# A change to a kernel

A Trainium2 kernel in raw Bass. Each change is traced through the code before it is run; then its result is given, and at the end why.

## The inputs

From the reference program:

~~~python
D_MODEL = 2048
BATCH = 1
SEQ = 1024
DEPTH = 1
CHUNK = 64
D_MIX = D_MODEL
EPS = 1e-6
A_WIDTH = D_MIX // 4
A_GROUPS = 4
A_GDIM = A_WIDTH // A_GROUPS
A_BLOCK = 128
B_HEAD_DIM = 64
B_HEADS = (D_MIX // 2) // B_HEAD_DIM
B_KV_HEADS = 4
B_GQA = B_HEADS // B_KV_HEADS
B_WIDTH = B_HEADS * B_HEAD_DIM
B_KV_WIDTH = B_KV_HEADS * B_HEAD_DIM
WINDOW = 128
WIN_CHUNKS = WINDOW // CHUNK
BAND = WIN_CHUNKS * CHUNK
C_WIDTH = D_MIX - A_WIDTH - B_WIDTH
POOL_SIZES = (2, 4, 8, 16)
C_GROUPS = 4
C_GDIM = C_WIDTH // C_GROUPS
REL_BUCKETS = 32
REL_MAX_DIST = 128
IN_SIZES = (A_WIDTH, A_WIDTH, A_WIDTH,
            B_WIDTH, B_KV_WIDTH, B_KV_WIDTH, B_WIDTH,
            C_WIDTH, C_WIDTH)
D_IN = A_WIDTH * 3 + B_WIDTH * 2 + B_KV_WIDTH * 2 + C_WIDTH * 2
kernel_name = "hybrid_gmlp_swa_pool_streaming_encoder"
_drawn_inputs = setup_inputs
def setup_inputs(seed: int = 0) -> dict:
    key = jax.random.key(seed)
    ks = jax.random.split(key, 13)
    f32 = jnp.float32
    n = lambda k, shape: jax.random.normal(k, shape, dtype=f32)
    return {
        "x": n(ks[0], (BATCH, SEQ, D_MODEL)),
        "norm_g": 1.0 + 0.1 * n(ks[1], (DEPTH, D_MODEL)),
        "w_in": n(ks[2], (DEPTH, D_MODEL, D_IN)) * D_MODEL ** -0.5,
        "a_ln_g": 1.0 + 0.1 * n(ks[3], (DEPTH, A_WIDTH)),
        "a_ln_b": 0.1 * n(ks[4], (DEPTH, A_WIDTH)),
        "a_w_s": n(ks[5], (DEPTH, A_GROUPS, A_BLOCK, A_BLOCK)) * A_BLOCK ** -0.5,
        "a_b_s": 1.0 + 0.1 * n(ks[6], (DEPTH, A_GROUPS, A_BLOCK)),
        "b_sinks": n(ks[7], (DEPTH, B_HEADS)),
        "rel_bias": 0.5 * n(ks[8], (REL_BUCKETS, B_HEADS)),
        "c_w_pool": n(ks[9], (DEPTH, C_GROUPS, C_GDIM, C_GDIM)) * C_GDIM ** -0.5,
        "c_scale": 1.0 + 0.1 * n(ks[10], (DEPTH, C_WIDTH)),
        "w_out": n(ks[11], (DEPTH, D_MIX, D_MODEL)) * D_MIX ** -0.5,
        "final_g": 1.0 + 0.1 * n(ks[12], (D_MODEL,)),
    }
def setup_inputs(seed=0):
    import zlib
    import numpy as np
    out = dict(_drawn_inputs(seed))
    spreads = {}
    factors = {'a_ln_g': 3.791,
     'a_ln_b': 3.707,
     'a_b_s': 2.991,
     'b_sinks': 33.159,
     'rel_bias': 3.246,
     'c_scale': 2.752}
    for name, (base, spread) in spreads.items():
        noise = np.random.default_rng([zlib.crc32(name.encode()), seed]).standard_normal(out[name].shape)
        drawn = base * np.exp(spread * noise) if base else spread * noise
        out[name] = __import__('jax').numpy.asarray(drawn.astype(out[name].dtype))
    for name, factor in factors.items():
        out[name] = (out[name] * factor).astype(out[name].dtype)
    return out
~~~

## The kernel

This version passes the check below. Parts that the changes do not touch are left out, as marked.

~~~python
import math
from contextlib import ExitStack
import numpy as np
import concourse.bass as bass
from concourse import mybir
ALU = mybir.AluOpType
ACT = mybir.ActivationFunctionType
AX = mybir.AxisListType
F32 = mybir.dt.float32
F32R = mybir.dt.float32r
P = 128
SEQ, D = 1024, 2048
HALVES = 2
HS = SEQ // HALVES
ST = HS // P
KT = D // P
CHUNK = 64
HEADS, KV_HEADS, DH = 16, 4, 64
EPS = 1e-6
REL_BUCKETS, REL_MAX_DIST = 32, 128
REL = 192
# ... lines 22 to 27 stand in the diff
GATES = 20
T_TILES = 34
M_A, M_C = 8, 12
def t_index(g):
    return g if g < G_V else g - G_Q + 2
# ... lines 33 to 36 left out
        return 8 + g - G_UA
    return 16 + (g - G_C) // 2
def is_t(g):
# ... lines 40 to 45 stand in the diff
          c_scale, final_g, out):
    table = nc.dram_tensor("rel_table", [CHUNK, HEADS, REL], F32).ap()
    with ExitStack() as ctx:
        def sb(name, shape, dt=F32):
            return ctx.enter_context(nc.sbuf_tensor(name, shape, dt))
        def psum(name):
            return ctx.enter_context(nc.psum_tensor(name, [P, 512], F32))
        def sem(name):
            return ctx.enter_context(nc.semaphore(name))
        op_hi = sb("op_hi", [P, KT, HS], F32R)
        op_lo = sb("op_lo", [P, KT, HS], F32R)
        mix = sb("mix", [P, KT, HS])
        raw = sb("raw", [P, 2, GW])
# ... lines 59 to 65 stand in the diff
        v_prev = sb("v_prev", [P, ST, KV_HEADS * DH])
        probs = sb("probs", [P, 528])
        probs_t = sb("probs_t", [P, 528])
        q_t = sb("q_t", [P, 528])
        pre = sb("pre", [P, 528])
# ... lines 71 to 73 left out
        ln_g_sb = sb("ln_g_sb", [P, 512])
        ln_b_sb = sb("ln_b_sb", [P, 512])
        w_s_sb = sb("w_s_sb", [P, 4, P])
        b_s_sb = sb("b_s_sb", [P, 4, P])
        sink_sb = sb("sink_sb", [P, HEADS])
        rel_sb = sb("rel_sb", [REL_BUCKETS, HEADS])
        one_hot_sb = sb("one_hot_sb", [REL_BUCKETS, REL])
        table_sb = sb("table_sb", [HEADS, REL])
        bias = sb("bias", [P, HEADS, P])
        inv_sb = sb("inv_sb", [P, 4, HIST])
        w_pool_sb = sb("w_pool_sb", [P, 4, P])
        c_scale_sb = sb("c_scale_sb", [P, 4])
        final_g_sb = sb("final_g_sb", [P, D])
# ... lines 87 to 90 left out
        eps_sb = sb("eps_sb", [P, 1])
        root_row = sb("root_row", [P, 4])
        rstd_col = sb("rstd_col", [P, 4])
# ... lines 94 to 102 left out
        ssq = sb("ssq", [P, ST, 4])
        ssq_sum = sb("ssq_sum", [P, ST])
        root_y = sb("root_y", [P, ST])
        rstd_y = sb("rstd_y", [P, ST])
        residual = [probs, probs_t, q_t, aux]
        T = [psum(f"t_bank{i}") for i in range(2)]
        N = [psum(f"n_bank{i}") for i in range(4)]
# ... lines 110 to 119 stand in the diff
        m_hi_done, m_lo_done = sem("m_hi_done"), sem("m_lo_done")
        consts_loaded, consts_set = sem("consts_loaded"), sem("consts_set")
        table_done, table_copied, table_stored, bias_loaded = (sem("table_done"), sem("table_copied"),
                                                               sem("table_stored"), sem("bias_loaded"))
        stats_done, root_done, rstd_done = sem("stats_done"), sem("root_done"), sem("rstd_done")
        t_evac, v_evac, v_saved, va_evac = sem("t_evac"), sem("v_evac"), sem("v_saved"), sem("va_evac")
        v_ready = sem("v_ready")
        ln_var, ln_root, ln_done = sem("ln_var"), sem("ln_root"), sem("ln_done")
        s_ready, shifted, exp_done, p_ready = sem("s_ready"), sem("shifted"), sem("exp_done"), sem("p_ready")
        pt_ready, pt_evac, o_ready, o_evac = sem("pt_ready"), sem("pt_evac"), sem("o_ready"), sem("o_evac")
# ... lines 130 to 170 stand in the diff
                            sp.wait_ge(m_lo_done, KT * (half + 1))
                        else:
                            sp.wait_ge(y_evac, ST * n)
                        for st in range(ST):
# ... lines 175 to 191 stand in the diff
        def _(pool):
            settled = [0]
            def settle(ins):
                settled[0] += 1
                ins.then_inc(pool_settled, 1)
                pool.wait_ge(pool_settled, settled[0])
            pool.memset(ones[:], 1.0).then_inc(consts_set, 1)
            pool.memset(eps_sb[:], EPS).then_inc(consts_set, 1)
# ... lines 200 to 238 stand in the diff
                        sc.wait_ge(ssq_done, n)
                    sc.activation(act[:, 0:512], mix[:, 4 * st + c, :], ACT.Square,
                                  accum_out=ssq[:, st, c:c + 1]).then_inc(ssq_done, 1)
# ... lines 242 to 265 stand in the diff
                else:
                    sc.wait_ge(group_done, GROUPS * half + G_OUT)
# ... lines 268 to 308 stand in the diff
                    if g >= 1 and is_gate(g - 1):
                        n = GATES * half + gate_index(g - 1)
                        sc.wait_ge(t_evac, T_TILES * half + t_index(g - 1) + 1)
# ... lines 312 to 318 stand in the diff
                    n = g - 1 - SLOT_PT
                    if 0 <= n < PIECES:
# ... lines 321 to 326 left out
                    if 0 <= n < PIECES:
                        m = PIECES * half + n
                        sc.wait_ge(shifted, 2 * m + 2)
                        sc.activation(sink_e[:], sink_d[:], ACT.Exp).then_inc(exp_done, 1)
                        sc.activation(probs[:, 0:512], probs[:, 0:512], ACT.Exp).then_inc(exp_done, 1)
                    if g == G_OUT - 1:
                        for kt in range(KT - 1):
# ... lines 334 to 349 stand in the diff
            def settle(ins):
# ... lines 351 to 362 stand in the diff
                ve.wait_ge(x_hi_done, KT * half + kt + 1)
                ve.scalar_tensor_tensor(out=op_lo[:, kt, :], in0=src, scalar=norm_g_sb[:, kt:kt + 1],
                                        in1=op_hi[:, kt, :].bitcast(F32), op0=ALU.mult, op1=ALU.subtract
                                        ).then_inc(x_lo_done, 1)
# ... lines 367 to 408 left out
            def layer_norm(st):
                view = mix[:, M_A:M_A + 4, P * st:P * st + P]
                settle(ve.tensor_scalar(view, view, mean_var[:, st, 0:1], rstd_ln[:, st:st + 1],
                                        ALU.subtract, ALU.mult))
                settle(ve.tensor_tensor(view, view, ln_g_sb[:].rearrange("p (j d) -> p j d", j=4), ALU.mult))
                ve.tensor_tensor(view, view, ln_b_sb[:].rearrange("p (j d) -> p j d", j=4), ALU.add
                                 ).then_inc(ln_done, 1)
            def pool_means(half, j):
# ... lines 417 to 426 left out
                if half == 0:
                    settle(last)
                    settle(ve.tensor_tensor(head_sum[:], src[:, HIST:2 * HIST], inv_sb[:, j, :], ALU.mult))
# ... lines 430 to 481 stand in the diff
                        ve.wait_ge(rstd_done, 2 * half + 2)
                        for pair in range(2):
                            take(half, pair, k_t[:, pair, CHUNK:CHUNK + HS])
# ... lines 485 to 492 left out
                    if g == G_Q:
                        for st in range(ST):
                            ve.wait_ge(va_evac, ST * half + st + 1)
                            for_stats = mix[:, M_A:M_A + 4, P * st:P * st + P]
                            settle(ve.bn_stats(bn[:, st, :], for_stats))
                            last = ve.bn_aggr(mean_var[:, st, :], bn[:, st, :])
                            if st < ST - 1:
# ... lines 500 to 509 stand in the diff
                            m = PIECES * half + (h - G_Q)
                            if m >= 1:
# ... lines 512 to 528 left out
                    n = g - 1 - SLOT_PV
                    if 0 <= n < PIECES:
# ... lines 531 to 549 stand in the diff
                            ve.wait_ge(sgu_ready, 4 * half + j + 1)
                            settle(ve.tensor_tensor(
                                aux[:, 0:HS].rearrange("p (b i) -> p b i", b=4),
# ... lines 553 to 570 left out
                    if g == G_OUT - 1:
                        for kt in range(KT - 1):
# ... lines 573 to 587 stand in the diff
                return part[:, slot, at:at + n]
            def three(psum_out, stat, mov, first, last):
                pe.matmul(psum_out, stat[0], mov[0], start=first, stop=False)
# ... lines 591 to 605 stand in the diff
                    mm = three(bank[:], (w_tile(w_hi, G % 2, at, P), w_tile(w_lo, G % 2, at, P)),
# ... lines 607 to 627 stand in the diff
                    pe.wait_ge(y_evac, ST * 3 + st + 1)
                if g == G_VA:
                    pe.wait_ge(v_evac, ST * half + st + 1)
# ... lines 631 to 637 stand in the diff
                pe.wait_ge(t_evac, T_TILES * half + t_index(G_Q + 2 * i) + 1)
                if n == 0:
                    pe.wait_ge(va_evac, ST * (half + 1))
# ... lines 641 to 664 left out
            def values(half, n):
# ... lines 666 to 671 left out
                for tl in range(2):
                    st = 2 * tp + tl
                    for a in range(2):
                        kv = 2 * (i // 4) + a
                        d, at = slice(64 * kv, 64 * kv + 64), (2 * a + tl) * P
                        for c, vals in enumerate((v_prev, v)):
                            mm = pe.matmul(O_bank[64 * a:64 * a + 64, P * tl + 64 * c:P * tl + 64 * c + 64],
# ... lines 679 to 700 stand in the diff
                        pe.matmul(E[0][:], ones[:], rstd_row[:], start=True, stop=True)
                        for st in range(ST):
                            mm = pe.matmul(E[1][:, st:st + 1], rstd_row[:, P * st:P * st + P], ones[:, 0:1],
# ... lines 704 to 737 left out
    def rows(m, at, width):
        part = m[:, at:at + width].reshape(KT, P, width).transpose(1, 0, 2)
        n = GW // width
        return part.reshape(P, KT // n, GW).transpose(1, 0, 2)
# ... lines 742 to 756 left out
def kernel(x, norm_g, w_in, a_ln_g, a_ln_b, a_w_s, a_b_s, b_sinks, rel_bias, c_w_pool, c_scale, w_out, final_g):
    import concourse.bacc as bacc
    from concourse.bass_utils import run_bass_kernel_spmd
    (x, norm_g, w_in, a_ln_g, a_ln_b, a_w_s, a_b_s, b_sinks, rel_bias, c_w_pool, c_scale, w_out, final_g) = (
        np.asarray(a) for a in (x, norm_g, w_in, a_ln_g, a_ln_b, a_w_s, a_b_s, b_sinks, rel_bias, c_w_pool,
                                c_scale, w_out, final_g))
    heads = np.array([h for i in range(8) for h in tile_heads(i)])
    one_hot = (t5_bucket(np.arange(REL) - 127)[None, :] == np.arange(REL_BUCKETS)[:, None]).astype(np.float32)
    counts = np.array([[1.0 / min(t + 1, window) for t in range(HIST)] for window in POOLS], np.float32)
    arrays = {
# ... lines 767 to 776 left out
        "inv_count": counts.reshape(1, 4 * HIST),
        "w_pool": c_w_pool[0].transpose(1, 0, 2).reshape(P, 4 * P),
        "c_scale": c_scale[0].reshape(4, P).T,
# ... lines 780 to 786 stand in the diff
    build(nc, *args, out)
    r = run_bass_kernel_spmd(nc, [arrays], core_ids=[0])
    return r.results[0]["out_dram"].reshape(1, SEQ, D)
~~~

## The check

Each version is built for the chip and then run in the instruction-level simulator with its race detector on. The run must end, and the outputs must be finite and agree with the reference within bounds. A version can fail by a data race, a semaphore race, a deadlock, NaN or inf, wrong values, a read of memory that it has not written, or a refusal by the build. The simulator fills memory that was never written with NaN and refuses most reads of bytes that still belong to an earlier tile.

## Change 1, to the kernel above

~~~diff
--- before.py
+++ after.py
@@ -22,6 +22,10 @@
 POOLS = (2, 4, 8, 16)
 HIST = 16
 G_K, G_V, G_VA, G_Q, G_UA, G_GA, G_C, G_OUT, GROUPS = 0, 2, 4, 8, 24, 28, 32, 40, 56
+G_LAST = GROUPS - 4
+TOTAL = 2 * GROUPS + 4
+N_OUTPUTS = 6
+G_LN = G_Q + 4
 GW = 2048
 PIECES = 16
 SLOT_S, SLOT_PT, SLOT_PV = 9, 10, 11
@@ -40,6 +44,23 @@
     return g < G_V or G_Q <= g < G_OUT
 def is_gate(g):
     return (G_Q <= g < G_UA and g % 2 == 1) or G_UA <= g < G_C or (G_C <= g < G_OUT and g % 2 == 1)
+def split_index(G, sub):
+    return 2 * sub + G if G < 2 else 2 * G + sub
+def wait_loaded(eng, raw_loaded, first_loaded, G, sub):
+    if G < 2:
+        eng.wait_ge(first_loaded[2 * G + sub], 16)
+    else:
+        eng.wait_ge(raw_loaded[G % 2], 16 * (G // 2))
+def wait_output(eng, bank_done, group_done, half, u, st):
+    end = (G_VA, G_Q, G_OUT + 4, G_OUT + 8, G_OUT + 12, GROUPS)[u]
+    if half == 1 and u == N_OUTPUTS - 1:
+        last, end = (1, end) if st < 2 else (3, end + 4)
+    else:
+        last = ST - 1
+    if st == last:
+        eng.wait_ge(group_done, GROUPS * half + end)
+    else:
+        eng.wait_ge(bank_done[st], N_OUTPUTS * half + u + 1)
 def tile_heads(i):
     return 8 * (i // 4) + i % 4, 8 * (i // 4) + 4 + i % 4
 def build(nc, x, x_t, w, norm_g, ln_g, ln_b, w_s, b_s, sinks, rel_bias, one_hot, inv_count, w_pool,
@@ -59,7 +80,7 @@
         w_hi = sb("w_hi", [P, 2, GW], F32R)
         w_lo = sb("w_lo", [P, 2, GW], F32R)
         x_raw = sb("x_raw", [P, 2, HS])
-        x_sq = sb("x_sq", [P, HS])
+        x_sq = sb("x_sq", [P, 2, HS])
         rstd_row = sb("rstd_row", [P, HS])
         k_t = sb("k_t", [P, 2, CHUNK + HS])
         v = sb("v", [P, ST, KV_HEADS * DH])
@@ -110,10 +131,12 @@
         E = [psum(f"e_bank{i}") for i in range(2)]
         S_bank, PT_bank, O_bank = (N[0], N[3]), N[1], N[2]
         raw_loaded = [sem(f"raw_loaded{i}") for i in range(2)]
+        first_loaded = [sem(f"first_loaded{i}") for i in range(4)]
         hi_done, lo_done, group_done = sem("hi_done"), sem("lo_done"), sem("group_done")
         norm_g_loaded = sem("norm_g_loaded")
-        x_loaded = [sem(f"x_loaded{i}") for i in range(KT // 4)]
-        x_raw_loaded = sem("x_raw_loaded")
+        x_loaded = [sem(f"x_loaded{i}") for i in range(KT // 2)]
+        x_raw_loaded = [sem(f"x_raw_loaded{i}") for i in range(2)]
+        bank_done = [sem(f"bank_done{i}") for i in range(ST)]
         x_hi_done, x_lo_done, x_sq_done, x_acc_done = (sem("x_hi_done"), sem("x_lo_done"), sem("x_sq_done"),
                                                        sem("x_acc_done"))
         x_read = sem("x_read")
@@ -130,41 +153,65 @@
         gate_fn, gate_used = sem("gate_fn"), sem("gate_used")
         sgu_ready, pool_in, pool_ready = sem("sgu_ready"), sem("pool_in"), sem("pool_ready")
         res_loaded = [sem(f"res_loaded{i}") for i in range(ST)]
-        y_evac, ssq_done, ssq_summed, y_root, y_normed, y_stored = (sem("y_evac"), sem("ssq_done"), sem("ssq_summed"), sem("y_root"),
+        y_evac, y_scaled, y_inverted, ssq_done, ssq_summed, y_root, y_normed, y_stored = (sem("y_evac"), sem("y_scaled"), sem("y_inverted"), sem("ssq_done"), sem("ssq_summed"), sem("y_root"),
                                                         sem("y_normed"), sem("y_stored"))
         dve_settled, act_settled, pool_settled = sem("dve_settled"), sem("act_settled"), sem("pool_settled")
         block = ctx.enter_context(nc.Block())
         @block.sync
         def _(sp):
             def store(sp, half, st):
-                sp.wait_ge(y_normed, ST * half + st + 1)
+                if half == 0:
+                    sp.wait_ge(y_normed, st + 1)
+                else:
+                    sp.wait_ge(y_normed, ST + 2 * st + 2)
+                    sp.wait_ge(y_scaled, st + 1)
                 s0 = HS * half + P * st
                 sp.dma_start(out[s0:s0 + P, :], mix[:, 4 * st:4 * st + 4, :].rearrange("p c d -> p (c d)")
                              ).then_inc(y_stored, 16)
             def load_group(G):
-                if G >= 2:
-                    sp.wait_ge(lo_done, 2 * (G - 1))
-                sp.dma_start(raw[:, G % 2, :], w[G % GROUPS]).then_inc(raw_loaded[G % 2], 16)
+                sp.wait_ge(lo_done, max(2 * (G - 1), 4))
+                g = G % GROUPS if G < 2 * GROUPS else G % GROUPS + G_LAST
+                sp.dma_start(raw[:, G % 2, :], w[g]).then_inc(raw_loaded[G % 2], 16)
+            def load_first(G, sub):
+                sp.dma_start(raw[:, G, 1024 * sub:1024 * sub + 1024], w[G, :, 1024 * sub:1024 * sub + 1024]
+                             ).then_inc(first_loaded[2 * G + sub], 16)
+            def load_x(a):
+                sp.dma_start(mix[:, 2 * a:2 * a + 2, :].rearrange("p k s -> p (k s)"),
+                             x_t[0, a // 2, :, 1024 * (a % 2):1024 * (a % 2) + 1024]).then_inc(x_loaded[a], 16)
             sp.dma_start(norm_g_sb[:], norm_g).then_inc(norm_g_loaded, 16)
+            load_first(0, 0)
             for a in range(KT // 4):
-                sp.dma_start(mix[:, 4 * a:4 * a + 4, :].rearrange("p k s -> p (k s)"),
-                             x_t[0, a]).then_inc(x_loaded[a], 16)
-                if a < 2:
-                    load_group(a)
-            sp.wait_ge(table_copied, 1)
-            sp.dma_start(table.rearrange("q h r -> h q r"),
-                         table_sb[:].unsqueeze(1).broadcast_to([HEADS, CHUNK, REL])).then_inc(table_stored, 16)
-            sp.wait_ge(table_stored, 16)
-            for q0, q1, s0, s1, at in ((0, 64, 0, 64, 127), (0, 64, 64, 128, 63), (64, 128, 0, 128, 63)):
-                sp.dma_start(bias[q0:q1, :, s0:s1],
-                             bass.AP(table.tensor, at, [[HEADS * REL - 1, CHUNK], [REL, HEADS], [1, s1 - s0]])
-                             ).then_inc(bias_loaded, 16)
+                load_x(a)
+            load_first(1, 0)
+            for a in range(KT // 4, KT // 2):
+                load_x(a)
+            load_first(0, 1)
+            load_first(1, 1)
+            def rows(a, n):
+                return bass.AP(a.tensor, 0, [[0, P], [1, n]])
+            for dst, src in ((rel_sb[:], rel_bias), (one_hot_sb[:], one_hot), (sink_sb[:], rows(sinks, HEADS)),
+                             (ln_g_sb[:], rows(ln_g, 512)), (ln_b_sb[:], rows(ln_b, 512)),
+                             (w_s_sb[:].rearrange("p g i -> p (g i)"), w_s),
+                             (b_s_sb[:].rearrange("p g i -> p (g i)"), rows(b_s, 512)),
+                             (inv_sb[:].rearrange("p g i -> p (g i)"), rows(inv_count, 4 * HIST)),
+                             (w_pool_sb[:].rearrange("p g i -> p (g i)"), w_pool), (c_scale_sb[:], c_scale),
+                             (final_g_sb[:], rows(final_g, D))):
+                sp.dma_start(dst, src).then_inc(consts_loaded, 16)
             for half in range(HALVES):
-                for g in range(GROUPS):
+                for g in range(GROUPS + 4 * half):
                     G = GROUPS * half + g
-                    if G + 2 < GROUPS * HALVES:
+                    if G + 2 < TOTAL:
                         load_group(G + 2)
-                    if g >= G_OUT and g % 4 == 1:
+                    if half == 0 and g == 2:
+                        sp.wait_ge(table_copied, 1)
+                        sp.dma_start(table.rearrange("q h r -> h q r"),
+                                     table_sb[:].unsqueeze(1).broadcast_to([HEADS, CHUNK, REL])).then_inc(table_stored, 16)
+                        sp.wait_ge(table_stored, 16)
+                        for q0, q1, s0, s1, at in ((0, 64, 0, 64, 127), (0, 64, 64, 128, 63), (64, 128, 0, 128, 63)):
+                            sp.dma_start(bias[q0:q1, :, s0:s1],
+                                         bass.AP(table.tensor, at, [[HEADS * REL - 1, CHUNK], [REL, HEADS], [1, s1 - s0]])
+                                         ).then_inc(bias_loaded, 16)
+                    if G_OUT <= g < GROUPS and g % 4 == 1:
                         c = (g - G_OUT) // 4
                         n = 4 * half + c
                         if c == 0:
@@ -175,17 +222,19 @@
                             s0 = HS * half + P * st
                             sp.dma_start(residual[st][:, 0:512], x[s0:s0 + P, 512 * c:512 * c + 512]
                                          ).then_inc(res_loaded[st], 16)
-                    if half == 0 and g >= G_OUT + 12:
-                        for a in range(2 * (g - G_OUT - 12), 2 * (g - G_OUT - 12) + 2):
-                            if a >= 1:
-                                sp.wait_ge(x_lo_done, KT + 2 * a)
-                                sp.wait_ge(x_sq_done, KT + 2 * a)
-                            sp.dma_start(x_raw[:].rearrange("p k s -> p (k s)"),
-                                         x_t[1, a // 2, :, 1024 * (a % 2):1024 * (a % 2) + 1024]
-                                         ).then_inc(x_raw_loaded, 16)
+                    if half == 0 and g >= G_LAST:
+                        for kt in range(4 * (g - G_LAST), 4 * (g - G_LAST) + 4):
+                            if kt >= 2:
+                                sp.wait_ge(x_lo_done, KT + kt - 1)
+                                sp.wait_ge(x_sq_done, KT + kt - 1)
+                            sp.dma_start(x_raw[:, kt % 2, :], x_t[1, kt // 4, :, HS * (kt % 4):HS * (kt % 4) + HS]
+                                         ).then_inc(x_raw_loaded[kt % 2], 16)
                     if half == 1 and 1 <= g <= ST:
                         store(sp, 0, g - 1)
-            for st in range(ST):
+                    if half == 1 and g == GROUPS + 1:
+                        for st in range(2):
+                            store(sp, 1, st)
+            for st in range(2, ST):
                 store(sp, 1, st)
             sp.wait_ge(y_stored, 16 * ST * HALVES)
         @block.gpsimd
@@ -200,39 +249,16 @@
             settle(pool.memset(ident[:], 0.0))
             pool.affine_select(out=ident[:], in_=ident[:], compare_op=ALU.not_equal, fill=1.0, base=0,
                                pattern=[[-1, P]], channel_multiplier=1).then_inc(consts_set, 1)
-            def rows(a, n):
-                return bass.AP(a.tensor, 0, [[0, P], [1, n]])
-            for dst, src in ((rel_sb[:], rel_bias), (one_hot_sb[:], one_hot), (sink_sb[:], rows(sinks, HEADS)),
-                             (ln_g_sb[:], rows(ln_g, 512)), (ln_b_sb[:], rows(ln_b, 512)),
-                             (w_s_sb[:].rearrange("p g i -> p (g i)"), w_s),
-                             (b_s_sb[:].rearrange("p g i -> p (g i)"), rows(b_s, 512)),
-                             (inv_sb[:].rearrange("p g i -> p (g i)"), rows(inv_count, 4 * HIST)),
-                             (w_pool_sb[:].rearrange("p g i -> p (g i)"), w_pool), (c_scale_sb[:], c_scale),
-                             (final_g_sb[:], rows(final_g, D))):
-                pool.dma_start(dst, src).then_inc(consts_loaded, 16)
             for half in range(HALVES):
-                for kt in range(KT):
-                    n = KT * half + kt
-                    if half == 0:
-                        pool.wait_ge(x_loaded[kt // 4], 16)
-                        src = mix[:, kt, :]
-                    else:
-                        pool.wait_ge(x_raw_loaded, 16 * (kt // 2 + 1))
-                        src = x_raw[:, kt % 2, :]
-                    if kt == 0:
-                        if half == 1:
-                            pool.wait_ge(t_evac, T_TILES)
-                        pool.tensor_tensor(rstd_row[:], src, src, ALU.mult).then_inc(x_sq_done, 1)
-                        pool.wait_ge(x_sq_done, n + 1)
-                        continue
-                    pool.tensor_tensor(x_sq[:], src, src, ALU.mult).then_inc(x_sq_done, 1)
-                    pool.wait_ge(x_sq_done, n + 1)
-                    pool.tensor_tensor(rstd_row[:], rstd_row[:], x_sq[:], ALU.add).then_inc(x_acc_done, 1)
+                for kt in range(1, KT):
+                    pool.wait_ge(x_sq_done, KT * half + kt + 1)
+                    pool.tensor_tensor(rstd_row[:], rstd_row[:], x_sq[:, kt % 2, :], ALU.add
+                                       ).then_inc(x_acc_done, 1)
                     pool.wait_ge(x_acc_done, (KT - 1) * half + kt)
         @block.scalar
         def _(sc):
-            def square_y(half, c):
-                for st in range(ST):
+            def square_y(half, c, sts=range(ST)):
+                for st in sts:
                     n = ST * (4 * half + c) + st
                     sc.wait_ge(y_evac, n + 1)
                     if n >= 1:
@@ -242,24 +268,40 @@
             def root_of_y(half):
                 sc.wait_ge(ssq_summed, half + 1)
                 sc.activation(root_y[:], ssq_sum[:], ACT.Sqrt, bias=eps_sb[:], scale=1.0 / D
-                                     ).then_inc(y_root, 1)
-            def split_hi(G):
-                slot = G % 2
-                sc.wait_ge(raw_loaded[slot], 16 * (G // 2 + 1))
-                if G >= 2:
-                    sc.wait_ge(group_done, G - 1)
-                for s in range(2):
-                    sc.activation(w_hi[:, slot, 1024 * s:1024 * s + 1024], raw[:, slot, 1024 * s:1024 * s + 1024],
-                                  ACT.Copy).then_inc(hi_done, 1)
+                              ).then_inc(y_root, 1)
+            def finish_pair(p):
+                two = slice(2 * p, 2 * p + 2)
+                sc.wait_ge(ssq_summed, 2 + p)
+                sc.activation(root_y[:, two], ssq_sum[:, two], ACT.Sqrt, bias=eps_sb[:], scale=1.0 / D
+                              ).then_inc(y_root, 1)
+                sc.wait_ge(y_inverted, 2 + p)
+                for st in range(2 * p, 2 * p + 2):
+                    row = mix[:, 4 * st:4 * st + 2, :].rearrange("p c d -> p (c d)")
+                    sc.activation(row, row, ACT.Copy, scale=rstd_y[:, st:st + 1]).then_inc(y_scaled, 1)
+            def split_hi(G, subs=(0, 1)):
+                for sub in subs:
+                    wait_loaded(sc, raw_loaded, first_loaded, G, sub)
+                    if G >= 2:
+                        sc.wait_ge(group_done, G - 1)
+                    part = slice(1024 * sub, 1024 * sub + 1024)
+                    sc.activation(w_hi[:, G % 2, part], raw[:, G % 2, part], ACT.Copy).then_inc(hi_done, 1)
             def x_hi(half, kt):
                 src = mix[:, kt, :] if half == 0 else x_raw[:, kt % 2, :]
                 if half == 0:
-                    sc.wait_ge(x_loaded[kt // 4], 16)
+                    sc.wait_ge(x_loaded[kt // 2], 16)
                 else:
-                    sc.wait_ge(x_raw_loaded, 16 * (kt // 2 + 1))
-                    sc.wait_ge(group_done, G_OUT + 12 + kt // 4 + 1)
+                    sc.wait_ge(x_raw_loaded[kt % 2], 16 * (kt // 2 + 1))
+                    sc.wait_ge(group_done, G_LAST + kt // 4 + 1)
                 sc.activation(op_hi[:, kt, :], src, ACT.Copy, scale=norm_g_sb[:, kt:kt + 1]
                               ).then_inc(x_hi_done, 1)
+                if kt == 0:
+                    if half == 1:
+                        sc.wait_ge(t_evac, T_TILES)
+                    sc.activation(rstd_row[:], src, ACT.Square).then_inc(x_sq_done, 1)
+                else:
+                    if kt >= 3:
+                        sc.wait_ge(x_acc_done, (KT - 1) * half + kt - 2)
+                    sc.activation(x_sq[:, kt % 2, :], src, ACT.Square).then_inc(x_sq_done, 1)
             def mix_hi(half, kt):
                 if kt < 12:
                     sc.wait_ge(x_read, 3 * half + kt // 4 + 1)
@@ -268,41 +310,40 @@
                 sc.wait_ge(gate_used, GATES * (half + 1) - (1 if kt < KT - 1 else 0))
                 sc.activation(op_hi[:, kt, :], mix[:, kt, :], ACT.Copy).then_inc(m_hi_done, 1)
             sc.wait_ge(norm_g_loaded, 16)
-            for kt in range(4):
-                x_hi(0, kt)
-            split_hi(0)
-            for kt in range(4, KT):
-                x_hi(0, kt)
+            for G, sub, kts in ((0, 0, range(8)), (1, 0, range(8, KT)), (0, 1, ()), (1, 1, ())):
+                split_hi(G, (sub,))
+                for kt in kts:
+                    x_hi(0, kt)
             sc.wait_ge(consts_set, 3)
             for half in range(HALVES):
-                for g in range(GROUPS):
+                for g in range(GROUPS + 4 * half):
                     G = GROUPS * half + g
-                    if G + 1 < GROUPS * HALVES:
+                    if g == G_VA:
+                        sc.wait_ge(v_saved, half + 1)
+                        for st in range(ST):
+                            wait_output(sc, bank_done, group_done, half, 0, st)
+                            sc.activation(v[:, st, :], N[st][:, 0:256], ACT.Copy, scale=rstd_col[:, st:st + 1]
+                                          ).then_inc(v_evac, 1)
+                    if g == G_Q:
+                        if half == 1:
+                            sc.wait_ge(y_stored, 16 * ST)
+                        for st in range(ST):
+                            wait_output(sc, bank_done, group_done, half, 1, st)
+                            sc.activation(mix[:, M_A:M_A + 4, P * st:P * st + P],
+                                          N[st][:].rearrange("p (j d) -> p j d", j=4), ACT.Gelu,
+                                          scale=rstd_col[:, st:st + 1]).then_inc(va_evac, 1)
+                    if 2 <= G + 1 < TOTAL:
                         split_hi(G + 1)
                     if half == 1 and g == 0:
                         for kt in range(12, KT):
                             x_hi(1, kt)
-                    if g == 2:
+                    if g == G_V + 1:
                         sc.wait_ge(stats_done, half + 1)
                         sc.activation(rstd_row[:], E[0][:], ACT.Sqrt, bias=eps_sb[:], scale=1.0 / D
                                       ).then_inc(root_done, 1)
                         sc.activation(root_row[:], E[1][:, 0:4], ACT.Sqrt, bias=eps_sb[:], scale=1.0 / D
                                       ).then_inc(root_done, 1)
-                    if g == G_VA:
-                        sc.wait_ge(group_done, G)
-                        sc.wait_ge(rstd_done, 2 * (half + 1))
-                        sc.wait_ge(v_saved, half + 1)
-                        for st in range(ST):
-                            sc.activation(v[:, st, :], N[st][:, 0:256], ACT.Copy, scale=rstd_col[:, st:st + 1]
-                                          ).then_inc(v_evac, 1)
-                    if g == G_Q:
-                        sc.wait_ge(group_done, G)
-                        if half == 1:
-                            sc.wait_ge(y_stored, 16 * ST)
-                        for st in range(ST):
-                            sc.activation(mix[:, M_A:M_A + 4, P * st:P * st + P],
-                                          N[st][:].rearrange("p (j d) -> p j d", j=4), ACT.Gelu,
-                                          scale=rstd_col[:, st:st + 1]).then_inc(va_evac, 1)
+                    if g == G_LN - 1:
                         sc.wait_ge(ln_var, half + 1)
                         sc.activation(root_ln[:], mean_var[:, :, 1], ACT.Sqrt, bias=eps_sb[:]
                                       ).then_inc(ln_root, 1)
@@ -312,7 +353,7 @@
                         if n >= 1:
                             sc.wait_ge(gate_used, n)
                         if g - 1 < G_UA:
-                            sc.activation(act[:, 0:HS], pre[:, 0:HS], ACT.Exp, scale=-1.0).then_inc(gate_fn, 1)
+                            sc.activation(act[:, 0:HS], pre[:, 0:HS], ACT.Tanh, scale=0.5).then_inc(gate_fn, 1)
                         else:
                             sc.activation(act[:, 0:HS], pre[:, 0:HS], ACT.Gelu if g - 1 < G_GA else ACT.Silu
                                           ).then_inc(gate_fn, 1)
@@ -334,16 +375,19 @@
                             mix_hi(half, kt)
                     if g == G_OUT:
                         mix_hi(half, KT - 1)
-                    if g >= G_OUT + 4 and g % 4 == 0:
+                    if G_OUT + 4 <= g < GROUPS and g % 4 == 0:
                         square_y(half, (g - G_OUT) // 4 - 1)
                     if half == 1 and g == 0:
                         square_y(0, 3)
                         root_of_y(0)
-                    if half == 0 and g > G_OUT + 12:
-                        for kt in range(4 * (g - G_OUT - 13), 4 * (g - G_OUT - 12)):
+                    if half == 1 and g == GROUPS:
+                        square_y(1, 3, range(2))
+                        finish_pair(0)
+                    if half == 0 and g > G_LAST:
+                        for kt in range(4 * (g - G_LAST - 1), 4 * (g - G_LAST)):
                             x_hi(1, kt)
-            square_y(1, 3)
-            root_of_y(1)
+            square_y(1, 3, range(2, ST))
+            finish_pair(1)
         @block.vector
         def _(ve):
             settled = [0]
@@ -351,12 +395,11 @@
                 settled[0] += 1
                 ins.then_inc(dve_settled, 1)
                 ve.wait_ge(dve_settled, settled[0])
-            def split_lo(G):
-                slot = G % 2
-                for s in range(2):
-                    ve.wait_ge(hi_done, 2 * G + s + 1)
-                    part = slice(1024 * s, 1024 * s + 1024)
-                    ve.tensor_tensor(w_lo[:, slot, part], raw[:, slot, part], w_hi[:, slot, part].bitcast(F32),
+            def split_lo(G, subs=(0, 1)):
+                for sub in subs:
+                    ve.wait_ge(hi_done, split_index(G, sub) + 1)
+                    part = slice(1024 * sub, 1024 * sub + 1024)
+                    ve.tensor_tensor(w_lo[:, G % 2, part], raw[:, G % 2, part], w_hi[:, G % 2, part].bitcast(F32),
                                      ALU.subtract).then_inc(lo_done, 1)
             def x_lo(half, kt):
                 src = mix[:, kt, :] if half == 0 else x_raw[:, kt % 2, :]
@@ -430,52 +473,78 @@
                     last = ve.tensor_tensor(aux[:, HIST:2 * HIST], head_sum[:], probs[:, HIST:2 * HIST],
                                             ALU.subtract)
                 last.then_inc(pool_in, 1)
-            def take_y(half, c):
-                for st in range(ST):
-                    n = 4 * half + c
-                    if st == 0:
-                        ve.wait_ge(group_done, GROUPS * half + G_OUT + 4 * c + 4)
-                    ve.wait_ge(res_loaded[st], 16 * (n + 1))
+            def take_y(half, c, sts=range(ST)):
+                for st in sts:
+                    wait_output(ve, bank_done, group_done, half, 2 + c, st)
+                    ve.wait_ge(res_loaded[st], 16 * (4 * half + c + 1))
                     ve.tensor_tensor(mix[:, 4 * st + c, :], N[st][:], residual[st][:, 0:512], ALU.add
                                      ).then_inc(y_evac, 1)
-            def sum_ssq(half):
-                ve.wait_ge(ssq_done, 16 * (half + 1))
+            def sum_ssq():
+                ve.wait_ge(ssq_done, 16)
                 ve.tensor_reduce(ssq_sum[:], ssq[:], AX.X, ALU.add).then_inc(ssq_summed, 1)
-            def norm_y(half, st):
+            def norm_y(st):
                 if st == 0:
-                    ve.wait_ge(y_root, half + 1)
-                    settle(ve.reciprocal(rstd_y[:], root_y[:]))
+                    ve.wait_ge(y_root, 1)
+                    ve.reciprocal(rstd_y[:], root_y[:]).then_inc(y_inverted, 1)
+                    ve.wait_ge(y_inverted, 1)
                 row = mix[:, 4 * st:4 * st + 4, :].rearrange("p c d -> p (c d)")
                 ve.scalar_tensor_tensor(out=row, in0=row, scalar=rstd_y[:, st:st + 1], in1=final_g_sb[:],
                                         op0=ALU.mult, op1=ALU.mult).then_inc(y_normed, 1)
+            def weigh_y(c):
+                ve.wait_ge(ssq_done, 16 + 4 * c + 4)
+                for st in range(ST):
+                    tile = mix[:, 4 * st + c, :]
+                    settle(ve.tensor_tensor(tile, tile, final_g_sb[:, 512 * c:512 * c + 512], ALU.mult))
+            def finish_pair(p):
+                two = slice(2 * p, 2 * p + 2)
+                take_y(1, 3, range(2 * p, 2 * p + 2))
+                ve.wait_ge(ssq_done, 30 + 2 * p)
+                ve.tensor_reduce(ssq_sum[:, two], ssq[:, two, :], AX.X, ALU.add).then_inc(ssq_summed, 1)
+                ve.wait_ge(y_root, 2 + p)
+                ve.reciprocal(rstd_y[:, two], root_y[:, two]).then_inc(y_inverted, 1)
+                ve.wait_ge(y_inverted, 2 + p)
+                for st in range(2 * p, 2 * p + 2):
+                    tile = mix[:, 4 * st + 2, :]
+                    ve.tensor_scalar(tile, tile, rstd_y[:, st:st + 1], None, ALU.mult).then_inc(y_normed, 1)
+                    tile = mix[:, 4 * st + 3, :]
+                    ve.scalar_tensor_tensor(out=tile, in0=tile, scalar=rstd_y[:, st:st + 1],
+                                            in1=final_g_sb[:, 1536:2048], op0=ALU.mult, op1=ALU.mult
+                                            ).then_inc(y_normed, 1)
             ve.wait_ge(norm_g_loaded, 16)
-            for kt in range(4):
-                x_lo(0, kt)
-            split_lo(0)
-            for kt in range(4, KT):
-                x_lo(0, kt)
-            ve.wait_ge(table_done, 1)
-            ve.tensor_copy(table_sb[:], E[0][0:HEADS, 0:REL]).then_inc(table_copied, 1)
+            for G, sub, kts in ((0, 0, range(8)), (1, 0, range(8, KT)), (0, 1, ()), (1, 1, ())):
+                split_lo(G, (sub,))
+                for kt in kts:
+                    x_lo(0, kt)
             ve.memset(k_t[:, :, 0:CHUNK], 0.0)
             ve.memset(v_prev[:], 0.0)
             settle(ve.memset(hist[:], 0.0))
             ve.wait_ge(consts_loaded, 16 * 11)
             settle(ve.memset(w_s_sb[64:128, :, 0:64], 0.0))
             for half in range(HALVES):
-                for g in range(GROUPS):
+                for g in range(GROUPS + 4 * half):
                     G = GROUPS * half + g
-                    if G + 1 < GROUPS * HALVES:
+                    if G_OUT + 4 <= g < GROUPS and g % 4 == 0:
+                        take_y(half, (g - G_OUT) // 4 - 1)
+                    if half == 1 and g == 0:
+                        take_y(0, 3)
+                    if half == 1 and g == GROUPS:
+                        finish_pair(0)
+                    if 2 <= G + 1 < TOTAL:
                         split_lo(G + 1)
                     if half == 1 and g == 0:
                         for kt in range(12, KT):
                             x_lo(1, kt)
-                        take_y(0, 3)
-                        sum_ssq(0)
+                        sum_ssq()
                     if half == 1 and 1 <= g <= ST:
-                        norm_y(0, g - 1)
+                        norm_y(g - 1)
+                    if half == 1 and g in (G_OUT + 6, G_OUT + 10, G_OUT + 14):
+                        weigh_y((g - G_OUT - 6) // 4)
+                    if g == 1 and half == 0:
+                        ve.wait_ge(table_done, 1)
+                        ve.tensor_copy(table_sb[:], E[0][0:HEADS, 0:REL]).then_inc(table_copied, 1)
                     if g == 1 and half == 1:
                         ve.tensor_copy(k_t[:, :, 0:CHUNK], k_t[:, :, HS:HS + CHUNK])
-                    if g == 2:
+                    if g == G_V + 1:
                         ve.wait_ge(root_done, 2 * half + 2)
                         ve.reciprocal(rstd_row[:], rstd_row[:]).then_inc(rstd_done, 1)
                         ve.reciprocal(rstd_col[:], root_row[:]).then_inc(rstd_done, 1)
@@ -500,10 +569,10 @@
                                 settle(last)
                             else:
                                 last.then_inc(ln_var, 1)
-                    if g == G_Q + 1:
+                    if g == G_LN:
                         ve.wait_ge(ln_root, half + 1)
                         settle(ve.reciprocal(rstd_ln[:], root_ln[:]))
-                    if g >= 1 and is_t(g - 1) and g > 2:
+                    if g > G_Q and is_t(g - 1):
                         h = g - 1
                         ve.wait_ge(group_done, G)
                         if h < G_UA and h % 2 == 0:
@@ -531,19 +600,19 @@
                         m = PIECES * half + n
                         part = mix[:, n // 2, 256 * (n % 2):256 * (n % 2) + 256]
                         ve.wait_ge(o_ready, m + 1)
-                        ve.tensor_tensor(part, O_bank[:, 0:256], part, ALU.mult).then_inc(o_evac, 1)
-                    if G_Q + 1 <= g <= G_Q + ST:
-                        layer_norm(g - G_Q - 1)
+                        ve.scalar_tensor_tensor(out=part, in0=O_bank[:, 0:256], scalar=0.5, in1=part,
+                                                op0=ALU.mult, op1=ALU.mult).then_inc(o_evac, 1)
+                    if G_LN <= g < G_LN + ST:
+                        layer_norm(g - G_LN)
                     h = g - 1
                     if h >= 0 and is_gate(h):
                         gate_ready(half, h)
                         if h < G_UA:
-                            settle(ve.tensor_scalar(act[:, 0:HS], act[:, 0:HS], 1.0, None, ALU.add))
-                            settle(ve.reciprocal(act[:, 0:HS], act[:, 0:HS]))
                             if half == 1 and h == G_Q + 1:
                                 ve.wait_ge(y_stored, 16 * ST)
-                            ve.tensor_tensor(mix[:, (h - G_Q) // 2, :], pre[:, 0:HS], act[:, 0:HS], ALU.mult
-                                             ).then_inc(gate_used, 1)
+                            ve.scalar_tensor_tensor(out=mix[:, (h - G_Q) // 2, :], in0=act[:, 0:HS],
+                                                    scalar=1.0, in1=pre[:, 0:HS], op0=ALU.add, op1=ALU.mult
+                                                    ).then_inc(gate_used, 1)
                             ve.wait_ge(gate_used, GATES * half + gate_index(h) + 1)
                         elif h < G_GA:
                             j = h - G_UA
@@ -573,15 +642,10 @@
                             mix_lo(half, kt)
                     if g == G_OUT:
                         mix_lo(half, KT - 1)
-                    if g >= G_OUT + 4 and g % 4 == 0:
-                        take_y(half, (g - G_OUT) // 4 - 1)
-                    if half == 0 and g > G_OUT + 12:
-                        for kt in range(4 * (g - G_OUT - 13), 4 * (g - G_OUT - 12)):
+                    if half == 0 and g > G_LAST:
+                        for kt in range(4 * (g - G_LAST - 1), 4 * (g - G_LAST)):
                             x_lo(1, kt)
-            take_y(1, 3)
-            sum_ssq(1)
-            for st in range(ST):
-                norm_y(1, st)
+            finish_pair(1)
         @block.tensor
         def _(pe):
             def w_tile(part, slot, at, n):
@@ -591,15 +655,12 @@
                 pe.matmul(psum_out, stat[0], mov[1], start=False, stop=False)
                 return pe.matmul(psum_out, stat[1], mov[0], start=False, stop=last)
             def split_ready(G, s):
-                pe.wait_ge(lo_done, 2 * G + s + 1)
-            def t_tile(half, g):
-                G, n = GROUPS * half + g, T_TILES * half + t_index(g)
+                pe.wait_ge(lo_done, split_index(G, s) + 1)
+            def t_products(half, g, sub):
+                G = GROUPS * half + g
                 bank = T[t_index(g) % 2]
-                if n >= 2:
-                    pe.wait_ge(t_evac, n - 1)
-                for kt in range(KT):
-                    if kt % 8 == 0:
-                        split_ready(G, kt // 8)
+                split_ready(G, sub)
+                for kt in range(8 * sub, 8 * sub + 8):
                     if g == 0:
                         pe.wait_ge(x_lo_done, KT * half + kt + 1)
                     at = P * kt
@@ -607,21 +668,38 @@
                                (op_hi[:, kt, :], op_lo[:, kt, :]), kt == 0, kt == KT - 1)
                     if g == G_OUT - 1 and kt % 4 == 3 and kt < KT - 1:
                         mm.then_inc(x_read, 1)
-                mm.then_inc(group_done, 1)
-            def n_group(half, g, g0, width, kts):
+                if sub == 1:
+                    mm.then_inc(group_done, 1)
+            def t_free(half, g):
+                n = T_TILES * half + t_index(g)
+                if n >= 2:
+                    pe.wait_ge(t_evac, n - 1)
+            def k_tiles(half):
+                t_free(half, 0)
+                t_free(half, 1)
+                for sub in range(2):
+                    for g in range(2):
+                        t_products(half, g, sub)
+            def t_tile(half, g):
+                t_free(half, g)
+                for sub in range(2):
+                    t_products(half, g, sub)
+            def n_group(half, g, width, kts, sts=range(ST)):
                 G = GROUPS * half + g
                 for k, kt in enumerate(kts):
                     if k % (len(kts) // 2) == 0:
                         split_ready(G, k // (len(kts) // 2))
                     if g >= G_OUT and g < G_OUT + 4:
                         pe.wait_ge(m_lo_done, KT * half + kt + 1)
-                    for st in range(ST):
+                    for st in sts:
                         pos = slice(P * st, P * st + P)
                         if kt == 0:
                             n_free(half, g, st)
                         mm = three(N[st][:, 0:width], (op_hi[:, kt, pos], op_lo[:, kt, pos]),
                                    (w_tile(w_hi, G % 2, width * k, width), w_tile(w_lo, G % 2, width * k, width)),
                                    kt == 0, kt == KT - 1)
+                        if kt == KT - 1 and st != sts[-1]:
+                            mm.then_inc(bank_done[st], 1)
                 mm.then_inc(group_done, 1)
             def n_free(half, g, st):
                 if g == G_V and half == 1:
@@ -631,7 +709,8 @@
                 if g == G_OUT:
                     pe.wait_ge(o_evac, PIECES * (half + 1))
                 if g > G_OUT:
-                    pe.wait_ge(y_evac, ST * (4 * half + (g - G_OUT) // 4 - 1) + st + 1)
+                    c = min((g - G_OUT) // 4, 3)
+                    pe.wait_ge(y_evac, ST * (4 * half + c - 1) + st + 1)
             def scores(half, n):
                 i, tp, m = n // 2, n % 2, PIECES * half + n
                 pair = i // 4
@@ -679,22 +758,30 @@
                                            vals[:, st, d], probs_t[:, at + 64 * c:at + 64 * c + 64],
                                            start=True, stop=True)
                 mm.then_inc(o_ready, 1)
-            pe.wait_ge(consts_set, 3)
-            pe.wait_ge(consts_loaded, 16 * 11)
-            pe.matmul(E[0][0:HEADS, 0:REL], rel_sb[:], one_hot_sb[:], start=True, stop=True
-                      ).then_inc(table_done, 1)
             for half in range(HALVES):
-                for g in range(GROUPS):
-                    if is_t(g):
+                for g in range(GROUPS + 4 * half):
+                    if g == 0:
+                        k_tiles(half)
+                        if half == 0:
+                            pe.wait_ge(consts_set, 3)
+                            pe.wait_ge(consts_loaded, 16 * 11)
+                            pe.matmul(E[0][0:HEADS, 0:REL], rel_sb[:], one_hot_sb[:], start=True, stop=True
+                                      ).then_inc(table_done, 1)
+                    elif g == 1:
+                        pass
+                    elif is_t(g):
                         t_tile(half, g)
                     elif g < G_VA:
-                        n_group(half, g, G_V, 256, range(8 * (g - G_V), 8 * (g - G_V) + 8))
+                        n_group(half, g, 256, range(8 * (g - G_V), 8 * (g - G_V) + 8))
                     elif g < G_Q:
-                        n_group(half, g, G_VA, 512, range(4 * (g - G_VA), 4 * (g - G_VA) + 4))
+                        n_group(half, g, 512, range(4 * (g - G_VA), 4 * (g - G_VA) + 4))
                     else:
                         k0 = 4 * ((g - G_OUT) % 4)
-                        n_group(half, g, G_OUT, 512, range(k0, k0 + 4))
-                    if g == 1:
+                        sts = range(ST)
+                        if half == 1 and g >= G_LAST:
+                            sts = range(2) if g < GROUPS else range(2, ST)
+                        n_group(half, g, 512, range(k0, k0 + 4), sts)
+                    if g == 2:
                         pe.wait_ge(x_acc_done, (KT - 1) * (half + 1))
                         if half == 0:
                             pe.wait_ge(table_copied, 1)
@@ -780,7 +867,7 @@
         "final_g": final_g.reshape(1, D),
     }
     arrays = {f"{k}_dram": np.ascontiguousarray(a) for k, a in arrays.items()}
-    nc = bacc.Bacc("TRN2", target_bir_lowering=False, num_devices=1)
+    nc = bacc.Bacc("TRN2", target_bir_lowering=False, num_devices=1, dynamic_dma_scratch_size=1024)
     args = [nc.dram_tensor(k, a.shape, mybir.dt.from_np(a.dtype), kind="ExternalInput").ap()
             for k, a in arrays.items()]
     out = nc.dram_tensor("out_dram", (SEQ, D), F32, kind="ExternalOutput").ap()
~~~

### Trace

1. The diff, hunk by hunk.
- Constants: G_LAST=52, TOTAL=116, N_OUTPUTS=6, G_LN=12.
- Helpers: `split_index`, `wait_loaded`, `wait_output`.
- Buffers: `x_sq` gets two slots.
- Semaphores: `first_loaded`, eight `x_loaded`, two `x_raw_loaded`, `bank_done`, `y_scaled`, `y_inverted`.
- SP: split first loads, constants issued here, table store at g=2, x_raw loaded per kt, stores of half 1 in two pairs.
- Pool: its loop only accumulates `rstd_row`.
- ScalarE: squares x, evacuates N by bank, Tanh gates, scales half of y.
- VectorE: earlier `take_y`, `weigh_y`, `finish_pair`, layer norm from g=12, gate arithmetic.
- PE: `k_tiles` interleaved, last output split over `sts`, statistics after g=2.
- Host: DMA scratch 1024.

2. First weights. Does the lo count match its waits? ScalarE and VectorE both run (0,0), (1,0), (0,1), (1,1). `split_index` gives 0, 1, 2, 3. PE waits `lo_done` 1, 2, 3, 4 in the order g0/sub0, g1/sub0, g0/sub1, g1/sub1. From G=2 the index is 2G+sub, first value 4. It matches.

3. Raw slots. `load_group(2)` and `load_group(3)` wait `max(2*(G-1), 4)`=4, so both first groups are consumed. G=57 waits 112, which is groups 0..55. `raw_loaded[0]` first counts at G=2, and the wait is 16*(2//2)=16. Each quarter of the first two groups has its own semaphore, so no partial DMA counts mix.

4. w_hi slots. `split_hi(2)` waits `group_done` 1. The first `group_done` comes from g0 sub 1, the last reader of slot 0. G=3 waits 2. The interleave keeps that order. T[0] and T[1] are different banks, so the two open accumulation groups do not disturb each other. In half 1, `t_free` waits `t_evac` 33 and 34. Closed.

5. x squares. The write at kt≥3 waits `x_acc_done` 15*half+kt-2, which is the add that read slot kt%2 for kt-2. At half 1, kt=1 and 2 have no wait. Half 0's fifteen adds precede PE's `x_acc_done` 15 wait, whose `stats_done` ScalarE waited for. Pool waits KT*half+kt+1 before each add and `x_acc_done` after it. `rstd_row` is rewritten after `t_evac` 34. Closed.

6. x_raw. For kt≥2, SP waits `x_lo_done` and `x_sq_done` at 16+kt-1, i.e. kt-2 finished. kt=2 waits 17. Could this hang? SP at g=52 has already issued group 54 and waits for x_lo(1,0), which VectorE does at g=53 after `split_lo(54)`. SP at g=53 then loads 55, needing lo_done 108 (group 53, done at g=52). At g=55 the last loads need x_lo up to kt 13, done in half 1 g=0 after `take_y(0,3)` and `split_lo(57)`. Group 57 was issued before those loads. No cycle. `x_hi(1,kt)` waits `group_done` 52+kt//4+1, the last reader of op_hi[kt].

7. Table. PE makes it after `k_tiles`. VectorE copies it at g=1 after `split_lo(2)`, and PE waits `table_copied` after g=2. SP's loads before its own wait are G≤4, where `load_group(4)` needs lo_done 6, reached at VectorE g=1. Constants are issued on SP before the loop, and VectorE waits 176 = 16*11, so no cycle.

8. `bank_done`. The outputs are V, VA and four OUT columns, u=0..5. Each ordinary output increments banks 0..2 on the kt=15 product and `group_done` for bank 3. Half 0, c=0: `bank_done` 3, end 44. Half 1, u=5: st 0 waits 12, st 1 waits group_done 112, st 2 waits 12, st 3 waits 116. Bank 1 stops at 11 and nothing waits beyond. The Trainium skill's PSUM page states that different engines collide only on one bank and quadrant. The consumer's bank has finished here, while PE goes on in another.

9. Added groups. G=112..115 map to w[52..55]. `k0` is 0, 4, 8, 12. At g=52..55 `sts` is 0..1, at 56..59 it is 2..3. Each of the four banks gets start at kt=0 and stop at 15. `n_free` caps c at 3 and waits 24+st+1, meaning column 2 is evacuated. Gate and t-tile conditions are false from g=56, and the printed slot test gives n=45.

10. Evacuation before splitting. At g=4 ScalarE now waits `v_saved` before `split_hi(5)`, and its `rstd_done` wait is gone. If the increment sat behind VectorE's `split_lo(5)` this would hang; if it preceded the reciprocals at g=3, rstd_col would race. The `v_saved` producer is not printed. The printed VectorE block at g=3 waits `rstd_done` 2*half+2, and left-out lines follow it. If the save is in that block, both questions close; this stays a residual doubt. At g=8 ScalarE waits only PE and y_stored, so `split_hi(9)` follows without a cycle.

11. Layer norm. VectorE issues `ln_var` at g=8, ScalarE roots at g=11, VectorE waits `ln_root` at g=12 and normalises at 12..15. The sgu gates begin with g=24, leaving ample slots. The PE wait on `ln_done` is not printed.

12. Gates. Old value: pre/(1+exp(-pre)). New: (tanh(pre/2)+1)*pre, then times 0.5 at `O_bank` evacuation. The two are equal. The PSUM input is a single tensor, the other is in SBUF. `gate_used` is still waited after the product.

13. y of half 0. `take_y(0,3)` gives y_evac 16, ScalarE squares to ssq_done 16, then `ssq_summed` 1, `y_root` 1, `y_inverted` 1. y_normed reaches 4.

14. y of half 1. `weigh_y(0)` at g=46 waits ssq_done 20, so squares read unweighted values; columns 1 and 2 follow with 24 and 28. Column 3 is weighted in `finish_pair`. ScalarE scales columns 0..1, VectorE 2 and 3, so each column gets final_g and rstd once. ScalarE's `y_inverted` wait follows VectorE's settled weighing.

15. Counts of pair 0. `ssq_done` 30 after n=28, 29; `ssq_summed`, `y_root`, `y_inverted` all 2. ScalarE at g=56 first runs `split_hi(113)`, which needs group_done 112 and a load already issued, not VectorE's later work. VectorE waits before `split_lo(113)`, but ScalarE's part does not need that. Pair 1 uses 32 and 3. Stores wait y_normed 6, 8, 10, 12 and y_scaled 1..4. SP's pair 0 store at g=57 comes after load 115, the last one.

16. Space and build. `x_sq` grows 2048 bytes per partition. The total cannot be formed with allocations left out, while the scratch argument is reduced to 1024 and no printed Pool DMA remains. About fifteen semaphores are added, against the 256 on the core, of which some are reserved. The constant DMAs on SP show no cast or accumulate, so HWDGE may take them.

17. Weighing. No printed step gives a fault. The riskiest new access is ScalarE's read of rstd_col at g=4, resting on `sc.wait_ge(v_saved, half + 1)` behind `ve.wait_ge(rstd_done, 2 * half + 2)`. A hang or race there would need an unseen placement. The forecast is a pass.

Verdict before the run: it passes the check (chance of passing: 82 in 100).

### Result

The version passed the check.

## Why change 1 passed

A near version deadlocked:

~~~text
DeadlockException: Deadlock detected!
simulate(): machine quiescent with 53 timeline(s) still parked — deadlock:
  core 0 I-1958: parked on SemWait { wait: SyncWait { sync_type: semaphore, id: 106, ant_name: Some("hi_done"), wait_mode: sem_ge_imm, wait_value: Some(5), wait_reg: None }, receive_overhead_ns: 7 }
  core 0 I-4029: parked on SemWait { wait: SyncWait { sync_type: semaphore, id: 107, ant_name: Some("lo_done"), wait_mode: sem_ge_imm, wait_value: Some(5), wait_reg: None }, receive_overhead_ns: 29 }
[cut]
~~~

From that version to this one:

~~~diff
--- before.py
+++ after.py
@@ -198,12 +198,4 @@
                              (final_g_sb[:], rows(final_g, D))):
                 sp.dma_start(dst, src).then_inc(consts_loaded, 16)
-            sp.wait_ge(table_copied, 1)
-            sp.dma_start(table.rearrange("q h r -> h q r"),
-                         table_sb[:].unsqueeze(1).broadcast_to([HEADS, CHUNK, REL])).then_inc(table_stored, 16)
-            sp.wait_ge(table_stored, 16)
-            for q0, q1, s0, s1, at in ((0, 64, 0, 64, 127), (0, 64, 64, 128, 63), (64, 128, 0, 128, 63)):
-                sp.dma_start(bias[q0:q1, :, s0:s1],
-                             bass.AP(table.tensor, at, [[HEADS * REL - 1, CHUNK], [REL, HEADS], [1, s1 - s0]])
-                             ).then_inc(bias_loaded, 16)
             for half in range(HALVES):
                 for g in range(GROUPS + 4 * half):
@@ -211,4 +203,13 @@
                     if G + 2 < TOTAL:
                         load_group(G + 2)
+                    if half == 0 and g == 2:
+                        sp.wait_ge(table_copied, 1)
+                        sp.dma_start(table.rearrange("q h r -> h q r"),
+                                     table_sb[:].unsqueeze(1).broadcast_to([HEADS, CHUNK, REL])).then_inc(table_stored, 16)
+                        sp.wait_ge(table_stored, 16)
+                        for q0, q1, s0, s1, at in ((0, 64, 0, 64, 127), (0, 64, 64, 128, 63), (64, 128, 0, 128, 63)):
+                            sp.dma_start(bias[q0:q1, :, s0:s1],
+                                         bass.AP(table.tensor, at, [[HEADS * REL - 1, CHUNK], [REL, HEADS], [1, s1 - s0]])
+                                         ).then_inc(bias_loaded, 16)
                     if G_OUT <= g < GROUPS and g % 4 == 1:
                         c = (g - G_OUT) // 4
~~~

The easiest place to break is SP's table store. `wait_ge(table_copied, 1)` depends on VectorE's copy, which this change moved into the loop at `g == 1`, behind `split_lo(2)`. `split_lo(2)` waits for `hi_done` 5. That comes from `split_hi(2)`, whose `wait_loaded` needs `raw_loaded[0]` at 16, raised only by SP's `load_group(2)`.

The near version kept SP's wait before the loop that issues `load_group(2)`, so the cycle SP, ScalarE, VectorE, SP closed. Its message shows waits parked on `hi_done` 5 and `lo_done` 5, likely VectorE in `split_lo(2)` and PE in `split_ready(2, 0)`. The message is cut, so SP's own wait is read from the code.

Under `if half == 0 and g == 2:`, SP has already issued groups 2, 3 and 4. Group 4 needs `lo_done` 6, reached by `split_lo(2)` just before the copy, so nothing ahead of SP's wait depends on the store. In the kernel before the change the pre-loop wait was safe, because VectorE copied the table before its loop, after `split_lo(0)`. The deciding rule comes from the code: a wait holds back every later instruction that the same engine issues, loads included.

On a chip. No chip run of this version is shown, and a pass in the simulator leaves that open.

The trace in hindsight. The forecast was right. Step 7 decided it: it placed the copy after `split_lo(2)`, counted SP's loads up to group 4 and found `lo_done` 6 reached first. The near version's cycle is the one that step excludes, though step 17 named the g=4 evacuation as the riskiest place instead. Step 10 rested on left-out lines for where `v_saved` is raised, and guessed that it sits in the printed block at g=3. The pass settles that it neither hangs nor races in the simulator. Step 16 left the space total open, and the build accepted it. Step 11 left the PE's `ln_done` wait open, and the race detector raised nothing there.

To carry over. When a producer is moved into a pipelined loop behind a step that needs further loads, check that the engine issuing those loads does not wait for that producer before it has issued them.
